# A change to a kernel

A Trainium2 kernel in raw Bass. Each change is traced through the code before it is run; then its result is given, and at the end why.

## The inputs

From the reference program:

~~~python
D_MODEL = 1024
BATCH = 1
SEQ = 256
DEPTH = 2
HEAD_DIM = 64
N_A_LAYERS = DEPTH // 2
N_B_LAYERS = DEPTH - N_A_LAYERS
DIFF_HEADS = D_MODEL // (2 * HEAD_DIM)
DIL_GROUPS = ((128, 1), (512, 4), (2048, 16))
N_GROUPS = len(DIL_GROUPS)
DIL_HEADS = D_MODEL // HEAD_DIM
D_FF = 4 * D_MODEL
ROPE_THETA = 10000.0
BLOCK = 128
LAM_STD = 0.1
EPS = 1e-6
MEM_LEN = 256
CONV_WIDTH = 256
CONV_K = 3
RET_HEADS = 4
RET_QK_DIM = 64
RET_V_DIM = 128
RET_CHUNK = 128
RET_QK = RET_HEADS * RET_QK_DIM
RET_V = RET_HEADS * RET_V_DIM
ROPE_BASE = 10000.0
SG_GROUPS = 4
SG_GROUP_DIM = 64
SG_WIDTH = SG_GROUPS * SG_GROUP_DIM
SG_CHUNK = 128
N_BRANCH = 3
XA_HEADS = 4
XA_HEAD_DIM = D_MODEL // XA_HEADS
D_FF_2 = -(-8 * D_MODEL // (3 * 256)) * 256
IN_WIDTHS = (CONV_WIDTH, CONV_WIDTH, CONV_WIDTH,
             RET_QK, RET_QK, RET_V, RET_V,
             2 * SG_WIDTH,
             N_BRANCH * D_MODEL)
IN_COLS = int(sum(IN_WIDTHS))
_drawn_inputs = setup_inputs
def setup_inputs(seed=0):
    out = dict(first_inputs(seed))
    for name, value in second_inputs(seed + 1).items():
        if name != "x":
            out[name + "_2"] = value
    return out
def setup_inputs(seed=0):
    import zlib
    import numpy as np
    out = dict(_drawn_inputs(seed))
    spreads = {}
    factors = {'a_k_gain': 3.268,
     'a_lam_q1': 8.0,
     'a_sub_gain': 2.84,
     'kv_norm': 8.0,
     'kv_k_gain': 8.0,
     'b_norm': 8.0,
     'b_q_gain': 8.0,
     'norm_mix_2': 3.604,
     'ret_gn_2': 8.0,
     'sg_ln_2': 8.0,
     'norm_xa_2': 8.0,
     'norm_mem_2': 8.0,
     'norm_ffn_2': 5.353,
     'final_norm_2': 2.854}
    for name, (base, spread) in spreads.items():
        noise = np.random.default_rng([zlib.crc32(name.encode()), seed]).standard_normal(out[name].shape)
        drawn = base * np.exp(spread * noise) if base else spread * noise
        out[name] = __import__('jax').numpy.asarray(drawn.astype(out[name].dtype))
    for name, factor in factors.items():
        out[name] = (out[name] * factor).astype(out[name].dtype)
    return out
~~~

## The kernel

This version passes the check below. Parts that the changes do not touch are left out, as marked.

~~~python
import math
from contextlib import ExitStack
import numpy as np
import concourse.bass as bass
from concourse import mybir
from concourse.alu_op_type import AluOpType as ALU
ACT = mybir.ActivationFunctionType
F32, F32R, BF16, I32 = mybir.dt.float32, mybir.dt.float32r, mybir.dt.bfloat16, mybir.dt.int32
X = mybir.AxisListType.X
P = 128
EPS = 1e-6
RAW, SPLIT = 3, 3
AHEAD = SPLIT - 1
TILE = 2048
# ... lines 15 to 19 left out
class Marks:
# ... lines 21 to 28 left out
    def mark(self, name, key=None, by=1):
        s = self.sem(name)
        self.count[name] += by
        if key is not None:
            assert key not in self.seen, key
            self.seen[key] = (name, self.count[name])
        return s, by
    def at(self, *key):
        if self.known is None:
            self.asked.add(key)
            return self.sem("unknown"), 1
        name, value = self.known[key]
        return self.sem(name), value
# ... lines 42 to 61 left out
def build(nc, a, a_c, out, known):
    S, D = a["x"].shape[1:]
    T = S // P
    KD = D // P
    FF = a["m_w_up"].shape[2]
    FF2 = a["w1_2"].shape[2]
    L2 = a["w_in_2"].shape[0]
    G3 = a["kv_k_gain"].shape[0]
    ctx = ExitStack()
    with ctx:
        M = Marks(nc, ctx, known)
        mark, at = M.mark, M.at
# ... lines 74 to 80 left out
        whi = sb("whi", [P, SPLIT, TILE], F32R)
        wlo = sb("wlo", [P, SPLIT, TILE], F32R)
        x = sb("x_res", [P, T, D])
        nat, nat_r = sb_twice("nat", [P, T, D])
        h_both = sb("h_both", [P, KD, 2, S], F32R)
        hT = [(h_both[:, :, 0, :], h_both[:, :, 1, :]), (sb("hT1_hi", [P, KD, S], F32R), sb("hT1_lo", [P, KD, S], F32R))]
# ... lines 87 to 96 left out
        rsp = sb("rsp", [P, T])
# ... lines 98 to 113 left out
        ps = ctx.enter_context(nc.psum_tensor("ps", [P, 8, 512], F32))
# ... lines 115 to 120 left out
        for name, n in gain_rows(L2):
# ... lines 122 to 127 left out
        def kxn(w, k0, kc, n0, n):
            return w[k0 * P:(k0 + kc) * P, n0:n0 + n].rearrange("(c p) n -> p c n", p=P)
        def chunk_tiles(w, n0):
            for k0 in (0, 4):
                tiles.append((4, 512, [(kxn(w, k0, 4, n0, 512), 0, 512)]))
        def wide_tile(w, k0):
            tiles.append((2, 1024, [(kxn(w, k0, 2, 0, 1024), 0, 1024)]))
# ... lines 135 to 153 left out
        def halves_tiles(w):
            for k0 in (0, 4):
                for n0 in (0, 512):
                    tiles.append((4, 512, [(kxn(w, k0, 4, n0, 512), 0, 512)]))
# ... lines 158 to 173 left out
        NG = FF2 // 256
        for l in range(L2):
# ... lines 176 to 185 left out
            for j in range(NG + 1):
                if j < NG:
                    for k0 in (0, 4):
                        tiles.append((4, 512, [(kxn(a["w1_2"][l], k0, 4, j * 256, 256), 0, 256),
                                               (kxn(a["w3_2"][l], k0, 4, j * 256, 256), 256, 256)]))
# ... lines 191 to 217 left out
        mem_keys = [nc.dram_tensor(f"mem_keys{l}", [P, KD * S], F32, kind="Internal").ap() for l in range(L2)]
        mem_values = [nc.dram_tensor(f"mem_values{l}", [P, T * D], F32, kind="Internal").ap() for l in range(L2)]
# ... lines 220 to 251 left out
        gfin = kmf[:, 0:D]
        fin = vm
# ... lines 254 to 283 left out
        VMIX = [4 + 3 * l for l in range(L2)]
        XGAIN = {0: "a_norm", 1: "m0", 2: "b", 3: "m1"}
        for l in range(L2):
# ... lines 287 to 317 left out
        def _(sp):
# ... lines 319 to 321 left out
            for m, (kc, cols, srcs) in enumerate(tiles):
                slot = m % RAW
                if m >= RAW:
                    sp.wait_ge(*at("lo", m - RAW))
                view = raw[:, slot, :].rearrange("p (k n) -> p k n", k=kc)
                if m < 2:
                    for t in range(T):
                        last = sp.dma_start(x[:, t, m * 512:(m + 1) * 512], a["x"][0, t * P:(t + 1) * P, m * 512:(m + 1) * 512])
                        last.then_inc(*mark(f"x_loaded{m}", ("xload", m) if t == T - 1 else None, 16))
# ... lines 331 to 347 left out
                if m == MB + 29:
                    sp.wait_ge(*at("b av", 0, 3))
                    sp.wait_ge(*at("mem turned stored"))
                    sp.dma_start(mem2.rearrange("p k s -> p (k s)"), mem_turned).then_inc(*mark("mem_loaded", ("mem 2",), 16))
            for t in range(T):
                for n in range(2):
                    cols = slice(n * 512, (n + 1) * 512)
                    sp.wait_ge(*at("final", t, n))
                    sp.dma_start(out[0, t * P:(t + 1) * P, cols], fin[:, t, cols]).then_inc(*mark("stored", ("stored", t, n), 16))
            sp.wait_ge(*at("stored", T - 1, 1))
        @block.tensor
        def _(pe):
# ... lines 360 to 377 left out
            def tile(h, k0, banks, start, stop, turned=None, free=None, mid=None, early=None, by_block=False, event="T free"):
                m = c.m
                kc, cols, _ = tiles[m]
                hi, lo = h
                if m not in PARTS:
                    pe.wait_ge(*at("lo", m))
                n = min(512, cols)
                halves = range(cols // n)
                for outer in range(T) if by_block else halves:
                    for inner in halves if by_block else range(T):
                        t, half = (outer, inner) if by_block else (inner, outer)
                        if free is not None:
                            pe.wait_ge(*at(*free(t, half)))
                        if by_block and t == half == 1:
                            for part_ in range(2):
                                for k in range(kc):
                                    w = k * cols + half * n + part_ * S
                                    acc = ps[:, ACC if part_ else banks[t][half], 0:S]
                                    wh, wl = whi[:, m % SPLIT, w:w + S], wlo[:, m % SPLIT, w:w + S]
                                    xh, xl = hi[:, k0 + k, t * P:(t + 1) * P], lo[:, k0 + k, t * P:(t + 1) * P]
# ... lines 398 to 400 left out
                                ins.then_inc(*mark("products", ("acc", m, t, half) if part_ else ("acc first", m)))
                            continue
                        for k in range(kc):
                            if turned is not None and t == half == 0:
                                pe.wait_ge(*at(event if k % 2 else event + " 0", turned + (k0 + k) // 2))
                            if m in PARTS and t == 0 and k % (kc // PARTS[m]) == 0:
                                pe.wait_ge(*at(*part("lo", m, k * PARTS[m] // kc)))
                            w = k * cols + half * n
                            acc = ps[:, banks[t][half], 0:n]
                            wh, wl = whi[:, m % SPLIT, w:w + n], wlo[:, m % SPLIT, w:w + n]
                            xh, xl = hi[:, k0 + k, t * P:(t + 1) * P], lo[:, k0 + k, t * P:(t + 1) * P]
# ... lines 412 to 414 left out
                            if k == kc - 1:
                                ins.then_inc(*mark("products", ("acc", m, t, half)))
                            if m == 0 and t == 0 and k == 0:
                                x_half(0, 1)
                            if early is not None and t == half == 0 and k == kc - 1:
                                early()
                            if mid is not None and (half, t, k) == ((0, T - 1, kc // 2 - 1) if cols == n else (1, 0, kc - 1)):
                                mid()
                c.m += 1
            def chunk(h, turned=None, k0=0, k1=KD, hooks=(None, None), early=None, late=None):
                ch = c.ch
                free = (lambda t, half: ("acc free", ch - 1, t)) if ch else None
                for mid, first in zip(hooks, (early, late)):
                    if k0 < k1:
                        kc = tiles[c.m][0]
                        tile(h, k0, ACCB, k0 == 0, k0 + kc == KD, turned, free if k0 == 0 else None, mid, first)
                        k0 += kc
                if k0 == KD:
# ... lines 433 to 446 left out
            def scores(i, p):
                if p:
                    pe.wait_ge(*at("exp", i, p - 1))
                elif i:
# ... lines 451 to 516 left out
            def b_scores(half, i):
# ... lines 518 to 521 left out
                elif half:
# ... lines 523 to 559 left out
            def b_hook(hook):
                half, step, p, turned = b_steps(hook)
                if p is not None:
                    b_av(half, p)
                if step is not None:
                    b_scores(half, step)
                if turned is not None:
                    b_turn_p(half, turned)
                if hook in B_TURNS:
                    b_turn(*B_TURNS[hook])
            def up_chunk(turned=None, early=None, slot=None, n=0, mid=None, h=hT[0]):
                ch = c.ch
                hi, lo = h
                for k0 in (0, 4):
                    m = c.m
                    pe.wait_ge(*at("lo", m))
                    for nb in range(4):
                        if k0 == 0 and nb % 2 == 0:
                            pe.wait_ge(*at("acc free", ch - 1, nb // 2))
                        for k in range(4):
                            if turned is not None and nb == 0:
                                pe.wait_ge(*at("T free" if k % 2 else "T free 0", turned + (k0 + k) // 2))
                            w = k * 512 + nb * P
                            acc = ps[:, ACC + nb // 2, (nb % 2) * S:(nb % 2 + 1) * S]
                            wh, wl = whi[:, m % SPLIT, w:w + P], wlo[:, m % SPLIT, w:w + P]
                            xh, xl = hi[:, k0 + k, :], lo[:, k0 + k, :]
                            pe.matmul(acc, wh, xh, start=k0 == k == nb % 2 == 0, stop=False)
                            pe.matmul(acc, wh, xl, start=False, stop=False)
                            ins = pe.matmul(acc, wl, xh, start=False, stop=k0 == 4 and k == 3 and nb % 2 == 1)
                        if nb % 2:
                            ins.then_inc(*mark("products", ("acc", m, nb // 2, 0)))
                        if early is not None and k0 == 0 and nb == 1:
                            early()
                        if mid is not None and nb == 1:
                            mid(n + k0 // 4)
                    c.m += 1
                    if k0 == 4:
                        c.ch += 1
                    if slot is not None:
                        slot(n + k0 // 4)
            def up_apart(banks, turned=None, early=None, second=False):
                ch = c.ch
# ... lines 602 to 625 stand in the diff
                G = FF // 512
                up_apart(UP_FIRST, tx[v], lambda: x_half(v, 1))
                for j in range(1, G + 1):
                    if j < G:
                        up_apart(UP_LATER, second=j == 1)
                    for i in range(2):
                        last = j == G and i == 1
                        pe.wait_ge(*at("up lo", v, j - 1, i))
                        tile(hT[1], 4 * ((j - 1) % 2) + 2 * i, DN, j == 1 and i == 0, last, None, None,
                             (lambda: x_half(v + 1, 0)) if last else None)
            pe.wait_ge(*at("constants"))
            transposes([grows[0:N1, 0, :]])
            transposes([grows[0:N2, 1, :]])
            warm(7)
            pe.wait_ge(*at("gains"))
            x_half(0, 0)
            warm(12)
            for n in range(A_UNITS):
                ch = c.ch
# ... lines 645 to 716 left out
            for l in range(L2):
                v = VMIX[l]
                for ci in range(6):
                    chunk(hT[0], tx[v], early=(lambda: x_half(v, 1)) if ci == 0 else None)
# ... lines 721 to 725 left out
                def ret_scores(p):
# ... lines 727 to 729 left out
                    elif l:
# ... lines 731 to 794 left out
                chunk(hT[1], tm[0], early=lambda: merged_half(1))
                chunk(hT[1], late=lambda: x_half(v + 1, 0))
                up_ = [None] * 4
                def xa_scores(h):
# ... lines 799 to 801 left out
                    elif h == 0:
# ... lines 803 to 816 left out
                def xa_values(h):
                    pe.wait_ge(*at("T free", up_[h]))
                    if h >= 2:
                        pe.wait_ge(*at("xo lo", l, h - 2))
                    elif h == 0:
# ... lines 822 to 850 left out
                for h in range(2):
                    pe.wait_ge(*at("xo lo", l, h))
# ... lines 853 to 858 left out
                for h in (2, 3):
                    pe.wait_ge(*at("xo lo", l, h))
# ... lines 861 to 868 left out
                ins.then_inc(*mark("row_turned", ("r turned", l)))
                for j in range(1, NG + 1):
                    if j < NG:
                        up_apart(UP_LATER, second=j == 1)
                    pe.wait_ge(*at("ff lo", l, j - 1))
                    final = j == NG and l == L2 - 1
                    tile(hT[1], 2 * ((j - 1) % 2), DN, j == 1, j == NG, None, None,
                         None if j < NG or final else lambda: x_half(v + 3, 0), None, final)
            assert c.m == NT
        @block.scalar
        def _(act):
# ... lines 880 to 882 left out
            def split(m):
# ... lines 884 to 886 left out
                if m >= SPLIT:
                    act.wait_ge(*at("acc", m - SPLIT, T - 1, tiles[m - SPLIT][1] // 1024))
                sc.activation(whi[:, m % SPLIT, :], raw[:, m % RAW, :], CP).then_inc(*mark("hi_ready", ("hi", m)))
            def split_part(m, j):
                act.wait_ge(*at(*part_landed(m, j)))
                cols = part_of(m, j)
                sc.activation(whi[:, m, cols], raw[:, m, cols], CP).then_inc(*mark("hi_ready", part("hi", m, j)))
            def tick():
                split(c.m + AHEAD)
                c.m += 1
            def hi_of(dst, gain=None, n=512, by_place=False):
                u = c.tu
                act.wait_ge(*at("T", u))
                b = ps[:, bank_of(u), 0:n].rearrange("p (k s) -> p k s", s=S)
                if gain is None:
                    ins = sc.activation(dst, b, CP)
                else:
                    for j in range(2):
                        d, s = dst[:, j, :], b[:, j, :]
# ... lines 906 to 911 stand in the diff
                for g in range(nk // 2):
                    d = dst[0][:, first + 2 * g:first + 2 * g + 2, :]
                    hi_of(d, None if gain is None else (lambda j: gain(2 * g + j)), 512, by_place)
            def x_half(v, n):
                if v in XGAIN:
                    turn(4, hT[0], lambda k: gcol(XGAIN[v], 4 * n + k), 4 * n, v == 2)
            def kv_hi(n):
                for k in range(4 * n, 4 * n + 4):
                    u = turned_at["b x"] + k // 2
                    act.wait_ge(*at("b in", u))
                    ins = sc.activation(by_position(hT[1][0][:, k, :]), by_token(ps[:, bank_of(u), k % 2 * S:(k % 2 + 1) * S]), CP,
                                        scale=gcol("kv", k))
                    if k % 2:
                        ins.then_inc(*mark("hi_turned", ("kv hi", u)))
            def plain(dst, n=512):
                u = c.tu
                act.wait_ge(*at("T", u))
                b = ps[:, TB + u % 2, 0:n]
                if len(dst.shape) == 3:
# ... lines 931 to 943 left out
            def begin(v, junk):
                tick()
                x_half(v, 1)
                stats(v, junk)
                if v == 2:
                    kv_hi(0)
            def out_of_acc(fn, dst, rs=None, n=512, ts=range(T)):
                ch, m = c.ch, c.m - 1
                if rs is not None:
                    act.wait_ge(*at(*rs[1]))
                for t in ts:
                    act.wait_ge(*at("acc", m, t, 0))
                    scale = 1.0 if rs is None else rs[0][:, t:t + 1]
                    ins = sc.activation(dst(t), ps[:, ACC + t, 0:n], fn, scale=scale)
# ... lines 958 to 962 left out
            def exps(i, p):
                act.wait_ge(*at("negmax", i, p))
                for t in range(T):
                    a0, b0 = SEGS[t]
                    for h in range(2):
                        hh = 2 * p + h
                        ins = sc.activation(prob(i, p, h)[:, a0:b0], ps[:, SC + h, a0:b0], ACT.Exp, scale=SCALE,
# ... lines 970 to 979 left out
            def b_out(half, p):
# ... lines 981 to 983 left out
                if half:
                    sc.activation(by_token(hT[1][0][:, 4 + p, :]), src, CP).then_inc(*mark("hi_turned", ("T hi", u)))
                else:
                    sc.activation(by_token(b_o[:, p, :]), src, CP).then_inc(*mark("turned_a", ("T free", u)))
            def b_hook(hook):
                half, step, p, turned = b_steps(hook)
                if p is not None:
                    b_out(half, p)
                if turned is not None:
                    c.tu = turned_at["b p", half, turned]
                    for h in range(1 if half else 2):
                        plain(b_pT[turned % 2][:, h, :])
                if step is not None:
# ... lines 997 to 1004 left out
                if hook in B_MEM_TURNS:
# ... lines 1006 to 1008 left out
                    for k in range(4 * B_MEM_TURNS[hook], 4 * B_MEM_TURNS[hook] + 4):
                        sc.activation(hT[0][0][:, k, :], mem2[:, k, :], CP, scale=gcol("mem1", k)).then_inc(
                            *mark("memory_hi", ("mem 2 hi", k)))
            def b_products(n):
                if n < B_PRODUCTS:
                    half, kind, g = b_chunk(n)
                    if kind == "v":
                        if half and g == 0:
                            act.wait_ge(*at("b av", 0, 3))
                        out_of_acc(CP, lambda tt: b_v[g][:, tt, :], (rsp, ("rsp",)))
# ... lines 1019 to 1028 left out
                elif n < B_PRODUCTS + 4:
# ... lines 1030 to 1051 left out
            def mlp(v, l):
                G = FF // 512
                for j in range(G + 1):
                    if j < G:
                        if j:
                            tick()
                        else:
                            begin(v, sq.rearrange("p t c -> p (t c)"))
# ... lines 1060 to 1116 left out
            def a_products(n):
                if n < A_UNITS:
# ... lines 1119 to 1129 left out
                    for tt in range(T):
# ... lines 1131 to 1133 left out
                        elif i:
# ... lines 1135 to 1137 left out
                elif n < A_UNITS + 4:
# ... lines 1139 to 1145 left out
                else:
                    k = (n - A_UNITS - 4) // 2
                    if k == 0:
                        act.wait_ge(*at("mem turned stored"))
# ... lines 1150 to 1164 left out
            for n in range(A_OUT):
# ... lines 1166 to 1194 left out
                if n == 5:
                    act.wait_ge(*at("rs mem", 0))
                    for t in range(T):
                        act.wait_ge(*at("sumsq m", 0, t))
                        ins = sc.activation(memr[:, t, :], memr[:, t, :], CP, scale=rst[:, 4 + t:5 + t])
# ... lines 1200 to 1205 left out
            for n in range(B_OUT):
                if n == 0:
                    begin(2, sq.rearrange("p t c -> p (t c)"))
# ... lines 1209 to 1227 left out
            junk2 = pnf[:, 4608:5632]
            for l in range(L2):
                v = VMIX[l]
                rs = rs_of(v)
                for ci in range(5):
                    if ci:
                        tick()
                    else:
                        begin(v, junk2)
# ... lines 1237 to 1304 left out
                def xexps(h):
# ... lines 1306 to 1308 left out
                    for t in range(T):
                        ins = sc.activation(px[h % 2][:, t, :], ps[:, SC + h % 2, t * S:(t + 1) * S], ACT.Exp, scale=rst[:, 4 + t:5 + t],
# ... lines 1311 to 1322 left out
                begin(v + 1, junk2)
# ... lines 1324 to 1330 left out
                xp_hi(0)
                xq_hi(2)
                xo_hi(0)
                xp_hi(1)
                xq_hi(3)
                c.ch += 2
                xo_hi(1)
                tick()
                xexps(2)
                xexps(3)
                xp_hi(2)
                xp_hi(3)
                tick()
                xo_hi(2)
                xo_hi(3)
                tick()
                tick()
                c.ch += 1
                c.tu = turned_at["xa end", l] - 2
# ... lines 1350 to 1359 stand in the diff
                            act.wait_ge(*at("acc", m, b, 0))
                            if j:
                                act.wait_ge(*at("acc free", c.ch - 1, b))
                            first = (UP_LATER if j else UP_FIRST)[2 * b]
                            sc.activation(f_low[b], ps[:, first:first + 2, S:2 * S], CP).then_inc(*mark("low_products", ("ff low", l, j, b)))
                        ff_low(0)
                        if j == 0:
                            ff_low(1)
                            act.wait_ge(*at("r turned", l))
                            sc.activation(r_row, ps[:, SC, 0:S], CP).then_inc(*mark("row_scales_turned", ("r row", l)))
                        act.wait_ge(*at("ff scaled", l, j))
# ... lines 1371 to 1376 stand in the diff
                        c.ch += 1
                    if j:
                        tick()
                x_half(v + 3, 0)
            v = VMIX[L2 - 1] + 3
            for t in range(T):
                for n in range(2):
                    if t == n == 1:
                        continue
                    act.wait_ge(*at("x", v, t, n))
                    if t or n:
                        act.wait_ge(*(at("sumsq half", t, 0) if n else at("sumsq half", t - 1, 1)))
                    sc.activation(junk2[:, 0:512], x[:, t, n * 512:(n + 1) * 512], ACT.Square, scale=D ** -0.5,
                                  accum_out=st[:, 2 * t + n:2 * t + n + 1]).then_inc(*mark("sumsq", ("sumsq half", t, n)))
            for part_ in range(2):
                act.wait_ge(*at("x last", part_))
                act.wait_ge(*(at("sumsq first") if part_ else at("sumsq half", 1, 0)))
                sc.activation(junk2[:, 0:S], x[:, 1, 512 + part_ * S:512 + (part_ + 1) * S], ACT.Square, scale=D ** -0.5,
                              accum_out=st[:, 3 + part_:4 + part_]).then_inc(*mark("sumsq", ("sumsq half", 1, 1) if part_ else ("sumsq first",)))
            act.wait_ge(*at("root", 0))
            for n in range(2):
                act.wait_ge(*at("gained", 0, n))
                part_ = fin[:, 0, n * 512:(n + 1) * 512]
                sc.activation(part_, part_, CP, scale=rsp[:, 0:1]).then_inc(*mark("final_ready_a", ("final", 0, n)))
            act.wait_ge(*at("root", 1))
            act.wait_ge(*at("gained", 1, 1))
            sc.activation(fin[:, 1, 512:1024], fin[:, 1, 512:1024], CP, scale=rsp[:, 1:2]).then_inc(
# ... lines 1404 to 1406 left out
        def _(dve):
            c = Walk()
            vec = nc.vector
            def split(m):
                if m >= NT:
                    return
                dve.wait_ge(*at("landed", m))
                dve.wait_ge(*at("hi", m))
                vec.tensor_tensor(wlo[:, m % SPLIT, :], raw[:, m % RAW, :], whi[:, m % SPLIT, :], ALU.subtract).then_inc(
                    *mark("lo_ready", ("lo", m)))
            def split_part(m, j):
                dve.wait_ge(*at(*part_landed(m, j)))
                dve.wait_ge(*at(*part("hi", m, j)))
                cols = part_of(m, j)
                vec.tensor_tensor(wlo[:, m, cols], raw[:, m, cols], whi[:, m, cols], ALU.subtract).then_inc(
                    *mark("lo_ready", part("lo", m, j)))
            def tick():
                split(c.m + AHEAD)
                c.m += 1
# ... lines 1426 to 1434 stand in the diff
                    for j in range(2):
# ... lines 1436 to 1441 stand in the diff
                ins.then_inc(*mark("lo_turned", (done, u)))
                c.tu += 1
            def turn(nk, h, gain=None, first=0, by_place=False):
                for g in range(nk // 2):
                    hi, lo = [b[:, first + 2 * g:first + 2 * g + 2, :] for b in h]
                    lo_of(hi, lo, None if gain is None else (lambda j: gain(2 * g + j)), 512, by_place)
            def x_half(v, n):
                if v in XGAIN:
                    turn(4, hT[0], lambda k: gcol(XGAIN[v], 4 * n + k), 4 * n, v == 2)
            def kv_lo(n):
                for k in range(4 * n, 4 * n + 4):
                    u = turned_at["b x"] + k // 2
                    dve.wait_ge(*at("kv hi", u))
                    hi, lo = [by_position(h[:, k, :]) for h in hT[1]]
                    ins = vec.scalar_tensor_tensor(lo, by_token(ps[:, bank_of(u), k % 2 * S:(k % 2 + 1) * S]), gcol("kv", k), hi,
                                                   ALU.mult, ALU.subtract)
                    ins.then_inc(*mark("lo_turned", ("T free" if k % 2 else "T free 0", u)))
            def skip(n=1):
                c.tu += n
# ... lines 1461 to 1479 left out
            def begin(v):
                x_half(v, 1)
                tick()
                row_rms(v)
# ... lines 1484 to 1567 left out
            def b_hook(hook, between=None):
                half, step, p, turned = b_steps(hook)
                if p is not None and half:
# ... lines 1571 to 1574 left out
                if step is not None:
                    b_maxes(half, step)
                if between is not None:
                    between()
                if turned is not None and half:
                    u = turned_at["b p", half, turned] + 1
                    dve.wait_ge(*at("T", u))
                    vec.tensor_copy(b_pT[turned % 2][:, 1, :], ps[:, TB + u % 2, :]).then_inc(*mark("turned_v", ("T free", u)))
                if step is not None:
                    b_reciprocal(half, step)
                if hook in B_MEM_TURNS:
                    for k in range(4 * B_MEM_TURNS[hook], 4 * B_MEM_TURNS[hook] + 4):
                        dve.wait_ge(*at("mem 2 hi", k))
                        vec.scalar_tensor_tensor(hT[0][1][:, k, :], mem2[:, k, :], gcol("mem1", k), hT[0][0][:, k, :],
                                                 ALU.mult, ALU.subtract).then_inc(*mark("memory_lo", ("mem 2 split", k)))
            def last_to_x(v):
                x_half(v, 0)
                add_chunk(v, 1, c.m)
                tick()
            def add_chunk(v, n, m):
                for t in range(T):
                    dve.wait_ge(*at("acc", m, t, 0))
                    xx = x[:, t, n * 512:(n + 1) * 512]
                    vec.tensor_tensor(xx, ps[:, ACC + t, :], xx, ALU.add).then_inc(*mark("residual", ("x", v, t, n)))
                    same[("acc free", c.ch, t)] = ("x", v, t, n)
                c.ch += 1
            def chunks_to_x(v, second_half=False):
                tick()
                if second_half:
                    turn(4, hT[1], None, 4)
                tick()
# ... lines 1606 to 1612 stand in the diff
                        xx = x[:, t, n * 512:(n + 1) * 512]
                        if scale is None:
                            ins = vec.tensor_tensor(xx, ps[:, DN[t][n], :], xx, ALU.add)
# ... lines 1616 to 1623 stand in the diff
            def mlp(v, l):
                G = FF // 512
                for j in range(G + 1):
                    if j == 0:
                        x_half(v, 1)
                    if j < G:
                        tick()
                        tick()
                        for b in range(2):
                            if j:
                                dve.wait_ge(*at("up lo", v, j - 1, b))
                            dve.wait_ge(*at("up low", v, j, b))
                            first = (UP_LATER if j else UP_FIRST)[2 * b]
                            settle(dve, vec.tensor_tensor(up_s[:, b, :].rearrange("p (k s) -> p k s", k=2), ps[:, first:first + 2, 0:S],
                                                          up_c[:, b, :].rearrange("p (k s) -> p k s", k=2), ALU.add),
                                   "up_sums", "acc free", c.ch, b)
                            vec.scalar_tensor_tensor(up_q[:, b, :], up_s[:, b, :], 0.0, up_s[:, b, :], ALU.max, ALU.mult).then_inc(
                                *mark("relu_squared", ("up", v, j, b)))
                        c.ch += 1
                        for b in range(2):
                            dve.wait_ge(*at("up hi", v, j, b))
                            k = 4 * (j % 2) + 2 * b
                            hi, lo = [h[:, k:k + 2, :].rearrange("p k s -> p (k s)") for h in hT[1]]
                            vec.tensor_tensor(lo, up_q[:, b, :], hi, ALU.subtract).then_inc(*mark("up_lo", ("up lo", v, j, b)))
# ... lines 1648 to 1659 left out
                down_to_x(v + 1, st[:, 2:2 + T])
            def rope_tables(first, last):
                cos_sin = csp if first else cs
                for ti in range(first, last):
# ... lines 1664 to 1696 left out
            for n in range(A_OUT):
# ... lines 1698 to 1732 left out
                if n in MEM_TURNS:
                    half = MEM_TURNS[n]
                    c.tu = turned_at["mem", half]
                    for k in range(4 * half, 4 * half + 4, 2):
                        dve.wait_ge(*at("mem kept", c.tu))
                        hi, lo = [h[:, k:k + 2, :] for h in hT[1]]
                        lo_of(hi, lo, lambda j: gcol("mem0", k + j))
# ... lines 1740 to 1747 left out
            for n in range(B_OUT):
# ... lines 1749 to 1751 left out
                elif n == B_OUT - 1:
# ... lines 1753 to 1757 left out
                first = second = None
                if 0 < n <= B_PRODUCTS:
                    half, kind, g = b_chunk(n - (n % 2 == 0))
                    i, s = NA + G3 * half + g, int(kind == "k")
                    if kind != "v" and n % 2:
                        second = lambda: heads_rms(i, s)
                    elif kind != "v":
                        first, second = (lambda: rotate_heads(i, s)), (lambda: rotate_sums(i, s))
# ... lines 1766 to 1769 left out
                b_hook(2 * n + 1, second)
                if n < 2:
                    kv_lo(n)
                if n == B_PRODUCTS + 1:
                    dve.wait_ge(*at("b o hi"))
                    hi, lo = [h[:, 0:4, :].rearrange("p k s -> p (k s)") for h in hT[1]]
                    vec.tensor_tensor(lo, b_o.rearrange("p k s -> p (k s)"), hi, ALU.subtract).then_inc(*mark("o_split", ("b o split",)))
# ... lines 1777 to 1784 left out
            for l in range(L2):
                v = VMIX[l]
                for ci in range(5):
                    if ci:
                        tick()
                    else:
                        begin(v)
# ... lines 1792 to 1822 left out
                for gi in range(6):
# ... lines 1824 to 1849 left out
                    if gi == 0:
                        decayed(0)
                        u = c.tu
                        dve.wait_ge(*at("T", u)); dve.wait_ge(*at("late"))
# ... lines 1854 to 1911 left out
                last = c.m
                for t in range(T):
                    gated(2, 1, last, 0, [t])
                    merge(2, 1, 0, [t])
                gated(2, 1, last, 1, [0])
                merge(2, 1, 1, [0])
                turn(4, hT[1])
                gated(2, 1, last, 1, [1])
# ... lines 1920 to 1922 left out
                def memory_lo(loaded, lo, hi, hi_key, key):
                    dve.wait_ge(*at(hi_key, l))
                    vec.tensor_tensor(lo, loaded, hi, ALU.subtract).then_inc(*mark("memory_lo", (key, l)))
# ... lines 1926 to 1932 left out
                def xq_lo(h):
                    dve.wait_ge(*at("q hi", l, h))
                    hi, lo = [b[:, 2 * h:2 * h + 2, :].rearrange("p k s -> p (k s)") for b in (q_hi, q_lo)]
                    vec.tensor_tensor(lo, ps[:, ACC + h % 2, :], hi, ALU.subtract).then_inc(*mark("q_split", ("q split", l, h)))
# ... lines 1937 to 1958 left out
                def xo_lo(h):
                    dve.wait_ge(*at("xo hi", l, h))
                    hi, lo = [b[:, 2 * h:2 * h + 2, :].rearrange("p k s -> p (k s)") for b in hT[1]]
                    vec.tensor_tensor(lo, ps[:, OB + h % 2, :], hi, ALU.subtract).then_inc(*mark("o_split", ("xo lo", l, h)))
# ... lines 1963 to 1995 left out
                    dve.wait_ge(*at("acc", turned_at["xa tile", l], t, 0))
# ... lines 1997 to 1999 left out
                for j in range(NG + 1):
                    if j < NG:
                        if j:
                            tick()
                        else:
                            begin(v + 2)
                            dve.wait_ge(*at("rs", v + 2))
                            vec.tensor_copy(r_wide, bc(rst[:, o:o + T], 2, P)).then_inc(*mark("row_scales_wide", ("r wide", l)))
                        tick()
                        def ff_sum(b, f):
                            first = (UP_LATER if j else UP_FIRST)[2 * b]
                            dve.wait_ge(*at("ff low", l, j, b))
                            settle(dve, vec.tensor_tensor(f, ps[:, first:first + 2, 0:S], f_low[b], ALU.add), "ff_sums", "acc free", c.ch, b)
                        ff_sum(0, f_a)
                        if j == 0:
                            ff_sum(1, f_b)
                            dve.wait_ge(*at("r row", l))
                        settle(dve, vec.tensor_tensor(f_a, f_a, bc(r_row, 1, 2), ALU.mult), "ff_scaled", "ff scaled", l, j)
                        dve.wait_ge(*at("fsig", l, j))
                        settle(dve, vec.tensor_tensor(f_s, f_s, f_a, ALU.mult), "ff_steps", "ff1", l, j)
                        settle(dve, vec.tensor_tensor(f_s, f_s, bc(r_row, 1, 2), ALU.mult), "ff_steps", "ff rows", l, j)
                        if j:
                            ff_sum(1, f_b)
                        settle(dve, vec.tensor_tensor(f_u, f_s, f_b, ALU.mult), "ff_ready", "ff", l, j)
                        dve.wait_ge(*at("ff hi", l, j))
# ... lines 2025 to 2034 stand in the diff
                cols = slice(n * 512, (n + 1) * 512)
                dve.wait_ge(*at("acc", c.m, t, n))
                vec.tensor_tensor(x[:, t, cols], ps[:, DN[t][n], :], x[:, t, cols], ALU.add).then_inc(*mark("residual", ("x", v, t, n)))
            def gained(t, n):
                cols = slice(n * 512, (n + 1) * 512)
                dve.wait_ge(*at("x", v, t, n))
                vec.tensor_tensor(fin[:, t, cols], x[:, t, cols], gfin[:, cols], ALU.mult).then_inc(*mark("gained", ("gained", t, n)))
            for n in range(2):
                residual(0, n)
                gained(0, n)
            residual(1, 0)
            for part_ in range(2):
                cols = slice(512 + part_ * S, 512 + (part_ + 1) * S)
                dve.wait_ge(*(at("acc", c.m, 1, 1) if part_ else at("acc first", c.m)))
                if part_ == 0:
# ... lines 2050 to 2061 stand in the diff
        def _(pool):
            g_ = nc.gpsimd
            def rotate(src, d_a, d_b, cos, sin, name, key):
                g_.tensor_tensor(d_a, src, cos, ALU.mult)
                g_.tensor_tensor(d_b[:, :, 0:32], src[:, :, 32:64], sin[:, :, 0:32], ALU.mult)
                settle(pool, g_.tensor_tensor(d_b[:, :, 32:64], src[:, :, 0:32], sin[:, :, 32:64], ALU.mult), name, *key, "r0")
                g_.tensor_tensor(src, d_a, d_b, ALU.add).then_inc(*mark(name, key))
            def head_roots(i, s):
                pool.wait_ge(*at("sq read", i, s))
                if i:
                    pool.wait_ge(*at("rope", i - 1, s))
                rr = rqk[:, s].rearrange("p t h -> p (t h)")
                if i < NA:
                    ins = g_.tensor_scalar(rr, st[:, 24:40], 1.0 / 64, EPS, ALU.mult, ALU.add)
                else:
                    for t in range(T):
                        ins = g_.tensor_scalar(rqk[:, s, t], st[:, 24 + 8 * t:32 + 8 * t], 1.0 / 64, msp[:, 1, t:t + 1], ALU.mult, ALU.add)
                settle(pool, ins, "mean_squares", "mean sq", i, s)
                g_.tensor_tensor(rr, rr, power[:].to_broadcast([P, 16]), ALU.pow).then_inc(*mark("head_scales", ("rqk", i, s)))
            def b_shares(half, i):
# ... lines 2082 to 2085 left out
            for i in range(NA):
                for s in range(2):
# ... lines 2088 to 2094 left out
                    if i == 1 and s == 0:
                        for half in range(2):
                            pool.wait_ge(*at("mem kept", turned_at["mem", half] + 1))
                        pool.dma_start(mem_turned, mem_t.rearrange("p k s -> p (k s)")).then_inc(
                            *mark("mem_turned_stored", ("mem turned stored",), 16))
# ... lines 2100 to 2110 left out
            g_.tensor_tensor(rsp[:], msp[:, 0], power[:].to_broadcast([P, T]), ALU.pow).then_inc(*mark("row_scales", ("rsp",)))
            for hook in range(2 * B_OUT):
                half, step, _p, _t = b_steps(hook)
                if step is not None:
# ... lines 2115 to 2130 left out
            pool.dma_start(tril, a_c["c_tril"]).then_inc(*mark("late_loaded", ("late",), 16))
            for l in range(L2):
# ... lines 2133 to 2154 left out
            pool.wait_ge(*at("x", VMIX[L2 - 1] + 2, T - 1, 1))
            pool.dma_start(gfin, a["final_norm_2"].partition_broadcast(P)).then_inc(*mark("final_gain_loaded", ("gfin",), 16))
# ... lines 2157 to 2159 left out
            g_.tensor_tensor(rsp[:, 0:1], msp[:, 0, 0:1], power[:], ALU.pow).then_inc(*mark("row_scales", ("root", 0)))
# ... lines 2161 to 2165 left out
            g_.tensor_tensor(rsp[:, 1:2], msp[:, 0, 1:2], power[:], ALU.pow).then_inc(*mark("row_scales", ("root", 1)))
# ... lines 2167 to 2170 left out
    T = S // P
# ... lines 2172 to 2201 left out
    S, G3 = inputs["x"].shape[1], inputs["kv_k_gain"].shape[0]
# ... lines 2203 to 2220 left out
~~~

## The check

Each version is built for the chip and then run in the instruction-level simulator with its race detector on. The run must end, and the outputs must be finite and agree with the reference within bounds. A version can fail by a data race, a semaphore race, a deadlock, NaN or inf, wrong values, a read of memory that it has not written, or a refusal by the build. The simulator fills memory that was never written with NaN and refuses most reads of bytes that still belong to an earlier tile.

## Change 1, to the kernel above

~~~diff
--- before.py
+++ after.py
@@ -602,24 +602,38 @@
                 hi = hT[0][0]
                 for k0 in (0, 4):
                     m = c.m
-                    pe.wait_ge(*at("lo", m))
-                    for nb in range(4):
-                        if k0 == 0 and (nb % 2 == 0 or early is not None and nb < 2) and not (second and nb == 0):
-                            pe.wait_ge(*at("acc free", ch - 1, nb if early is not None and nb < 2 else nb // 2))
-                        for k in range(4):
-                            if turned is not None and nb == 0:
-                                pe.wait_ge(*at("T free" if k % 2 else "T free 0", turned + (k0 + k) // 2))
-                            w = k * 512 + nb * P
-                            pe.matmul(ps[:, banks[nb], :], whi[:, m % SPLIT, w:w + P], h_both[:, k0 + k, :, :], start=k0 == k == 0,
-                                      stop=False)
-                        for k in range(4):
-                            w = k * 512 + nb * P
-                            ins = pe.matmul(ps[:, banks[nb], 0:S], wlo[:, m % SPLIT, w:w + P], hi[:, k0 + k, :], start=False,
-                                            stop=k0 == 4 and k == 3)
-                        if nb % 2:
-                            ins.then_inc(*mark("products", ("acc", m, nb // 2, 0)))
-                        if early is not None and k0 == 0 and nb == 1:
-                            early()
+                    def doubles():
+                        pe.wait_ge(*at("hi", m))
+                        for nb in range(4):
+                            if k0 == 0 and (nb % 2 == 0 or early is not None and nb < 2) and not (second and nb == 0):
+                                pe.wait_ge(*at("acc free", ch - 1, 0 if second else nb if early is not None and nb < 2 else nb // 2))
+                            for k in range(4):
+                                if turned is not None and k0 == nb == 0:
+                                    pe.wait_ge(*at("T free" if k % 2 else "T free 0", turned + k // 2))
+                                w = k * 512 + nb * P
+                                ins = pe.matmul(ps[:, banks[nb], :], whi[:, m % SPLIT, w:w + P], h_both[:, k0 + k, :, :],
+                                                start=k0 == k == 0, stop=k0 == 4 and k == 3)
+                            if k0 == 4 and nb % 2:
+                                ins.then_inc(*mark("products", ("acc", m, nb // 2, 0)))
+                            if early is not None and k0 == 0 and nb == 2:
+                                early()
+                    def singles():
+                        pe.wait_ge(*at("lo", m))
+                        for nb in range(4):
+                            for k in range(4):
+                                if turned is not None and k0 == 4 and nb == 0:
+                                    pe.wait_ge(*at("T free" if k % 2 else "T free 0", turned + (k0 + k) // 2))
+                                w = k * 512 + nb * P
+                                ins = pe.matmul(ps[:, banks[nb], 0:S], wlo[:, m % SPLIT, w:w + P], hi[:, k0 + k, :], start=False,
+                                                stop=False)
+                            if k0 == 0 and nb % 2:
+                                ins.then_inc(*mark("products", ("acc", m, nb // 2, 0)))
+                    if k0 == 0:
+                        doubles()
+                        singles()
+                    else:
+                        singles()
+                        doubles()
                     c.m += 1
                 c.ch += 1
             def mlp(v):
@@ -906,6 +920,8 @@
                         if by_place:
                             d, s = by_position(d), by_token(s)
                         ins = sc.activation(d, s, CP, scale=gain(j))
+                        if j == 0:
+                            ins.then_inc(*mark("hi_turned", ("T hi 0", u)))
                 ins.then_inc(*mark("hi_turned", ("T hi", u)))
                 c.tu += 1
             def turn(nk, dst, gain=None, first=0, by_place=False):
@@ -1350,10 +1366,10 @@
                 x_half(v + 2, 0)
                 for j in range(NG + 1):
                     if j < NG:
-                        if j:
+                        if j == 0:
+                            begin(v + 2, junk2)
+                        elif j > 1:
                             tick()
-                        else:
-                            begin(v + 2, junk2)
                         tick()
                         m = c.m - 1
                         def ff_low(b):
@@ -1371,6 +1387,8 @@
                         sc.activation(f_s, f_a, ACT.Sigmoid).then_inc(*mark("sigmoids", ("fsig", l, j)))
                         if j:
                             ff_low(1)
+                        if j == 0:
+                            tick()
                         act.wait_ge(*at("ff", l, j))
                         k = 2 * (j % 2)
                         sc.activation(hT[1][0][:, k:k + 2, :], f_u, CP).then_inc(*mark("ff_hi", ("ff hi", l, j)))
@@ -1426,9 +1444,9 @@
             def lo_of(hi, lo, gain=None, n=512, by_place=False):
                 u = c.tu
                 done = "b in" if by_place else "T free"
-                dve.wait_ge(*at("T hi", u))
                 b = ps[:, bank_of(u), 0:n].rearrange("p (k s) -> p k s", s=S)
                 if gain is None:
+                    dve.wait_ge(*at("T hi", u))
                     ins = vec.tensor_tensor(lo, b, hi, ALU.subtract)
                     same[(done + " 0", u)] = (done, u)
                 else:
@@ -1436,6 +1454,7 @@
                         l_, b_, h_ = lo[:, j, :], b[:, j, :], hi[:, j, :]
                         if by_place:
                             l_, b_, h_ = by_position(l_), by_token(b_), by_position(h_)
+                        dve.wait_ge(*at("T hi" if j else "T hi 0", u))
                         ins = vec.scalar_tensor_tensor(l_, b_, gain(j), h_, ALU.mult, ALU.subtract)
                         if j == 0:
                             ins.then_inc(*mark("lo_turned", (done + " 0", u)))
@@ -1606,7 +1625,7 @@
                 add_chunk(v, 0, c.m - 1)
                 tick()
                 last_to_x(v)
-            def down_to_x(v, scale=None):
+            def down_to_x(v, scale=None, late=False):
                 def add_half(n):
                     for t in range(T):
                         dve.wait_ge(*at("acc", last, t, n))
@@ -1616,8 +1635,10 @@
                         else:
                             ins = vec.scalar_tensor_tensor(xx, ps[:, DN[t][n], :], scale[:, t:t + 1], xx, ALU.mult, ALU.add)
                         ins.then_inc(*mark("residual", ("x", v, t, n)))
-                last = c.m
+                last = c.m + late
                 add_half(0)
+                if late:
+                    tick()
                 x_half(v, 0)
                 add_half(1)
                 tick()
@@ -2025,10 +2046,10 @@
                         hi, lo = [h[:, 2 * (j % 2):2 * (j % 2) + 2, :] for h in hT[1]]
                         vec.tensor_tensor(lo, f_u, hi, ALU.subtract).then_inc(*mark("ff_lo", ("ff lo", l, j)))
                         c.ch += 1
-                    if 0 < j < NG:
+                    if 0 < j < NG - (l < L2 - 1):
                         tick()
                 if l < L2 - 1:
-                    down_to_x(v + 3)
+                    down_to_x(v + 3, late=True)
             v = VMIX[L2 - 1] + 3
             dve.wait_ge(*at("gfin"))
             def residual(t, n):
@@ -2050,12 +2071,11 @@
                     settle(dve, vec.tensor_tensor(x[:, 1, 512:1024], ps[:, DN[1][1], :], x[:, 1, 512:1024], ALU.add), "residual", "x last", 0)
                 else:
                     settle(dve, vec.tensor_tensor(x[:, 1, cols], ps[:, ACC, 0:S], x[:, 1, cols], ALU.add), "residual", "x last", 1)
-            gained(1, 0)
             vec.tensor_tensor(fin[:, 1, 512:1024], x[:, 1, 512:1024], gfin[:, 512:1024], ALU.mult).then_inc(*mark("gained", ("gained", 1, 1)))
             c.m += 1
             dve.wait_ge(*at("root", 1))
-            dve.wait_ge(*at("gained", 1, 0))
-            vec.tensor_scalar(fin[:, 1, 0:512], fin[:, 1, 0:512], rsp[:, 1:2], None, ALU.mult).then_inc(
+            dve.wait_ge(*at("x", v, 1, 0))
+            vec.scalar_tensor_tensor(fin[:, 1, 0:512], x[:, 1, 0:512], rsp[:, 1:2], gfin[:, 0:512], ALU.mult, ALU.mult).then_inc(
                 *mark("final_ready_v", ("final", 1, 0)))
             assert c.m == NT
         @block.gpsimd
~~~

### Trace

1. The hunks, in order.
- `up_apart` (PE) is split into `doubles()` (`whi` against `h_both`, 512 columns) and `singles()` (`wlo`, columns 0:S). Order is doubles/singles at k0=0 and singles/doubles at k0=4. The waits on `hi`, `lo`, `acc free` and `T free`, the `early` point, the stop flags and the `acc` marks move.
- `hi_of` (ACT) adds the mark `("T hi 0", u)` on `hi_turned` after j=0.
- The ACT FF loop moves a tick from the start of j=1 into j=0, after `fsig`.
- `lo_of` (DVE) with a gain waits on `T hi 0` for j=0 and on `T hi` for j=1.
- `down_to_x` gains `late`, which sets `last = c.m + late` and adds a tick. The FF loop drops a DVE tick at j=NG-1 when another layer follows, and the call passes `late=True`.
- The tail removes `gained(1, 0)`. One `scalar_tensor_tensor` now forms `fin[:, 1, 0:512]`.

2. `up_apart` flags. At k0=0, doubles k=0 has `start=k0 == k == 0` over all 512 columns, so it clears the bank and overwrites. Singles then add into 0:256 with start False. At k0=4 singles add, then doubles add, and k=3 carries stop. Is any column written first by a matmul without start? No: each bank nb sees doubles k=0 first, and PE matmuls complete in program order as the Trainium skill's TensorE page states. The sums are the same products in another order.

3. `up_apart` operands. `doubles` waits on `("hi", m)`, the ACT write of `whi`; `singles` waits on `("lo", m)`, the DVE write of `wlo`. For k0=0, `T free 0` and `T free` are waited at nb=0 for turned and turned+1. For k0=4 the singles run first and wait on turned+2 and turned+3 before any matmul touches those columns, so the later doubles are covered. The `acc` mark follows singles nb=3 at k0=0 and doubles nb=3 at k0=4. In both cases it follows the last read of `whi` and `wlo` in slot m % 3, so the wait `at("acc", m - SPLIT, T - 1, ...)` still protects the slot.

4. `early` moves from nb=1 to nb=2. Can PE block there? With `early`, nb=0 waits on acc free (ch-1, 0) and nb=1 on (ch-1, 1). The wait at nb=2 is again (ch-1, 1), already met. Nothing new stands in front of the transposes.

5. `second` changes the nb=2 wait from (ch-1, 1) to (ch-1, 0). The values of `UP_FIRST` and `UP_LATER` are left out. If `UP_LATER[2:4]` is the pair that `UP_FIRST[0:2]` used, acc free index 0 is the right release: DVE's `ff_sum(0)` signals it after waiting on ACT's `ff low`. If it is another pair, a reader could be overrun. The deciding line is unseen, so this carries no verdict.

6. ACT ticks. FF2 = 2816, so NG = 11; the tiles from base are U0a U0b U1a U1b D0 U2a and so on, 33 in all. At j=0 two ticks give c.m = base+2 and m = base+1 = U0b. The added tick splits base+4 into U0b's slot, waiting on `acc(base+1, 1, 0)`, which `ff_low(1)` has already met at j=0. Then c.m = base+3. At j=1 one tick gives base+4, so m = base+3 = U1b, correct. At j=2 the end tick of j=1 and two ticks give base+7, m = base+6 = U2b, correct. The total is 3+2+9·3+1 = 33. Landing of base+4 needs `lo(base+1)`, made earlier by DVE, so no cycle arises.

7. DVE ticks in a non-last layer. j=0 gives 2, j=1..9 give 27, j=10 gives 2, so c.m = base+31 and `last` = base+32 = D10, correct. The split of base+32 occurred at the second tick of j=10, so D10 has its `wlo` before `add_half(0)` waits for its products. The late tick and the final tick bring c.m to base+33. No deadlock.

8. The tail. `x[:, 1, 0:512]` is covered by `at("x", v, 1, 0)`, `rsp[:, 1:2]` by `("root", 1)`, and `gfin` by the earlier `("gfin",)` wait. The product x·r·g equals the former x·g·r up to rounding. The only waits on `("gained", 1, 0)` printed are the removed ones. All operands are in SBUF, with the [P,1] scalar on DVE.

9. `T hi 0`. Does the producer exist? `hi_of` with a gain marks it for each u. The ACT lines pairing with the memory turns are left out; the printed `x_half` pairs match on both sides. The marks follow in order on one ACT queue, so the counts are sound.

10. What did the old wait protect? In `hi_of`, ACT reads `b = ps[:, bank_of(u), 0:n]` twice: j=0 over columns 0:256, j=1 over 256:512, all in one 2 KiB bank on 128 partitions. The old `dve.wait_ge(*at("T hi", u))` held DVE until both reads ended. Now DVE's j=0 `scalar_tensor_tensor` reads columns 0:256 of that bank as soon as the first ACT read completes. The second ACT read follows immediately on the ACT queue, with no wait between. Is that pair ordered by anything? The mark for j=1 is `T hi`, which DVE waits on only afterwards; ACT waits on nothing from DVE. They are unordered.

11. Do two reads of disjoint columns matter? The Trainium skill's PSUM page says ScalarE and VectorE on one bank and quadrant at once raise a collision, read against read and disjoint columns included, with wrong data returned. The printed code respects this elsewhere: `kv_hi` waits on `("b in", u)`, DVE's end of reading, before ACT reads the same bank again. That ACT copy uses none of DVE's result. The by-block tail likewise sends its second part to bank ACC so that DVE reads another bank. The new pair lacks such an order.

12. When it is met: the first `x_half(0, 0)` with gain `a_norm` already runs it, u after u, with ACT's second read starting as DVE's first does. This comes well before the FF changes. Steps 2 to 4 and 6 to 8 close; step 5 stays unseen. The forecast is a PSUM bank conflict between ACT and DVE in `hi_of`/`lo_of`. The remaining doubt is whether the detector counts two reads as a conflict.

Verdict before the run: it fails with a data race (chance of passing: 30 in 100).

### Result

The version failed with a data race.

~~~text
PsumBankConflict: PSUM bank conflict (core 0): DVE READ(ps) and the earlier Activation READ(ps) both use PSUM bank 2, partitions 0-31, and nothing orders them: the earlier instruction is Activation instruction #3 and engine DVE is only synchronized with Activation instructions through #2.
Prior Instruction I-11070 : ACT Activation out=[dt.float32r@h_both_set+512:[[4096, 128], [1, 256]]] in=[dt.float32@ps_set+1280:[[4096, 128], [1, 256]], 0, dt.float32@gT_set+1:[[160, 128], [1, 1]], 0] func=ActivationFunctionType.Copy  update:S[hi_turned]++1
Current Instruction I-13408 : DVE TensorScalarPtr wait:S[hi_turned]>=1 out=[dt.float32r@h_both_set+256:[[4096, 128], [1, 256]]] in=[dt.float32@ps_set+1024:[[4096, 128], [1, 256]], dt.float32@gT_set:[[160, 128], [1, 1]], dt.float32r@h_both_set:[[4096, 128], [1, 256]]] op0=AluOpType.mult reverse0=False op1=AluOpType.subtract reverse1=False apply_transpose=False is_tensor_scalar_addr=False is_scalar_tensor_tensor=True is_tensor_tensor_scan=False negate_second_output=False  update:S[lo_turned]++1
~~~

## Trying a fix

Steps 10 and 11 found it: `ps_set+1024` is DVE's j=0 read and `ps_set+1280` ACT's j=1 read, both in bank 2. The wait `hi_turned>=1` covers only `T hi 0`. The repair must order both ACT reads before DVE's first, then drop the unused mark.

~~~diff
--- before.py
+++ after.py
@@ -921,6 +921,4 @@
                             d, s = by_position(d), by_token(s)
                         ins = sc.activation(d, s, CP, scale=gain(j))
-                        if j == 0:
-                            ins.then_inc(*mark("hi_turned", ("T hi 0", u)))
                 ins.then_inc(*mark("hi_turned", ("T hi", u)))
                 c.tu += 1
@@ -1446,6 +1444,6 @@
                 done = "b in" if by_place else "T free"
                 b = ps[:, bank_of(u), 0:n].rearrange("p (k s) -> p k s", s=S)
+                dve.wait_ge(*at("T hi", u))
                 if gain is None:
-                    dve.wait_ge(*at("T hi", u))
                     ins = vec.tensor_tensor(lo, b, hi, ALU.subtract)
                     same[(done + " 0", u)] = (done, u)
@@ -1455,5 +1453,4 @@
                         if by_place:
                             l_, b_, h_ = by_position(l_), by_token(b_), by_position(h_)
-                        dve.wait_ge(*at("T hi" if j else "T hi 0", u))
                         ins = vec.scalar_tensor_tensor(l_, b_, gain(j), h_, ALU.mult, ALU.subtract)
                         if j == 0:
~~~

DVE now starts on the bank only after ACT's second read, in every gained turn, and `hi_turned` counts once per unit as before the change. The rest of the change stays: split `up_apart`, moved ticks, `late` and the fused tail. The remaining risk is step 5: the release index 0 for `second` is right only if `UP_LATER[2:4]` reuses the first pair of `UP_FIRST`, which is likely from the waits but not printed. Chance of passing: 84 in 100.

The patched version passed the check.

The pass confirms that the fault is gone and that no second one stood behind it under this check; the patched version was not run on a chip. The patch cures the fault. It gives up DVE's early start on the first half of each gained turn, and keeps the rest of the change. The order chosen is not the only one that meets the rule: ACT's second read could instead wait for DVE's first, which was not tried. The printed `kv_hi` and `kv_lo` need no mending: their mark `kv hi` follows both ACT reads. No hunk was tested alone.

## Why change 1 failed

The rule that decides the case is on the Trainium skill's PSUM page: two engines may not use one bank and quadrant at once. ScalarE read against VectorE read was measured there, disjoint columns included, and raised `PSUM_COLLISION` with mostly wrong data, so an overlap would harm a chip too. Before the change, `dve.wait_ge(*at("T hi", u))` ahead of both DVE reads kept the engines apart.

The trace in hindsight. The forecast was right. Step 10 decided it, and step 11 supplied the rule for two reads. The result settles step 12's doubt "whether the detector counts two reads as a conflict": it does. Step 5 rested on the left-out values of `UP_FIRST` and `UP_LATER`; the patched version keeps that changed wait, and the check accepted it. Step 9 noted left-out ACT lines for the memory turns. The tick counts in steps 6 and 7 recount correctly: 33 tiles for NG = 11, with D10 at base+32.

To carry over. When a semaphore is moved earlier so that a second engine can start on part of a PSUM tile, check whether the first engine's remaining accesses, reads included, fall in the same bank and quadrant; disjoint columns do not separate them.
